# A change to a kernel

A Trainium2 kernel in Tile. Each change is traced through the code before it is run; then its result is given, and at the end why.

## The inputs

From the reference program:

~~~python
D_MODEL = 1024
BATCH = 1
SEQ = 512
DEPTH = 1
HG_HEADS = 8
HG_DK = 128
HG_DV = D_MODEL // HG_HEADS
HG_CHUNK = 64
RET_HEADS = 8
RET_DV = D_MODEL // RET_HEADS
RET_DK = RET_DV // 2
RET_CHUNK = 128
ROPE_BASE = 10000.0
EPS = 1e-6
HG_Q = HG_HEADS * HG_DK
HG_V = HG_HEADS * HG_DV
RET_Q = RET_HEADS * RET_DK
RET_V = RET_HEADS * RET_DV
SPLITS = [HG_Q, HG_Q, HG_V, HG_V, RET_Q, RET_Q, RET_V, RET_V, D_MODEL, D_MODEL]
D_IN = sum(SPLITS)
DEPTH_2 = 2
N_A_LAYERS = DEPTH_2 // 2
N_B_LAYERS = DEPTH_2 - N_A_LAYERS
CONV_WIDTH = 31
HEAD_DIM = 64
N_HEADS = D_MODEL // HEAD_DIM
N_KV_HEADS = N_HEADS // 4
GROUP = N_HEADS // N_KV_HEADS
WINDOW = 128
BLOCK = 128
N_BUCKETS = 32
MAX_DISTANCE = 128
D_FF = -(-8 * D_MODEL // (3 * 256)) * 256
NEG_INF = -1e30
_drawn_inputs = setup_inputs
def setup_inputs(seed=0):
    out = dict(first_inputs(seed))
    for name, value in second_inputs(seed + 1).items():
        if name != "x":
            out[name + "_2"] = value
    return out
def setup_inputs(seed=0):
    import zlib
    import numpy as np
    out = dict(_drawn_inputs(seed))
    spreads = {}
    factors = {'norm_g': 3.268,
     'b_ada': 3.12,
     'hg_lb_logits': 7.003,
     'hg_norm_g': 8.0,
     'ret_norm_g': 8.0,
     'conv_b_pw1_2': 3.627,
     'conv_ln_b_2': 3.868,
     'norm_kv_2': 4.274,
     'sinks_2': 8.0}
    for name, (base, spread) in spreads.items():
        noise = np.random.default_rng([zlib.crc32(name.encode()), seed]).standard_normal(out[name].shape)
        drawn = base * np.exp(spread * noise) if base else spread * noise
        out[name] = __import__('jax').numpy.asarray(drawn.astype(out[name].dtype))
    for name, factor in factors.items():
        out[name] = (out[name] * factor).astype(out[name].dtype)
    return out
~~~

## The kernel

This version passes the check below. Parts that the changes do not touch are left out, as marked.

~~~python
from contextlib import ExitStack
import numpy as np
import concourse.bass as bass
import concourse.tile as tile
from concourse import mybir
from concourse._compat import with_exitstack
F32 = mybir.dt.float32
F32R = mybir.dt.float32r
U8 = mybir.dt.uint8
AF = mybir.ActivationFunctionType
ALU = mybir.AluOpType
AX = mybir.AxisListType
PSUM = bass.MemoryType.PSUM
DRAM = bass.MemoryType.DRAM
P = 128
S = 512
D = 1024
NT = S // P
KD = D // P
EPS = 1e-6
NEG = -1e30
# ... lines 22 to 28 stand in the diff
HG_RATE = 0.5
RET_RATE = 0.6
BKT = 384
def _constants():
    c = {}
    c["ident"] = np.eye(P, dtype=np.float32)
    lv = np.zeros((P, 7, 64), np.float32)
    for i in range(7):
        w = 1 << i
        for s in range(P):
            if (s // w) % 2 == 0:
# ... lines 40 to 44 left out
    ang = np.arange(S, dtype=f32)[None, :] * inv[:, None]
# ... lines 46 to 48 left out
    rel = (np.arange(S)[None, :] - np.arange(P)[:, None]).astype(np.float64)
# ... lines 50 to 55 left out
    oh = np.zeros((32, BKT), f32)
    ng = np.full((16, BKT), NEG, f32)
    for v in range(BKT):
        dist = 255 - v
        if 0 <= dist < P:
            oh[bucket[dist], v] = 1.0
            ng[:, v] = 0.0
    c["onehot"] = oh
    c["negrow"] = ng
    return c
@with_exitstack
def block_kernel(ctx: ExitStack, tc, a, out):
    nc = tc.nc
    sb = ctx.enter_context(tc.tile_pool(name="sb", bufs=1))
    psp = ctx.enter_context(tc.tile_pool(name="psp", bufs=1, space=PSUM))
    drp = ctx.enter_context(tc.tile_pool(name="drp", bufs=1, space=DRAM))
    V, A, G, T = nc.vector, nc.scalar, nc.gpsimd, nc.tensor
    mult, add, sub = ALU.mult, ALU.add, ALU.subtract
    ctx.enter_context(tc.manual_schedule(engines={mybir.EngineType.PE}))
    def const(name, shape, dt=F32):
        return sb.tile(shape, dt, name=name, tag=name)
    def big(name, dt=F32, shape=None):
        return sb.tile(shape or [P, 4096], dt, name=name, tag="big", bufs=7)
# ... lines 79 to 91 stand in the diff
    plan = []
    def plan_fm(w, c0):
        plan.append((w, 0, KD, [(c0, P)], None))
    def plan_pair(w, cols, perm):
        for k0 in range(0, KD, 4):
            plan.append((w, k0, 4, cols, perm))
    def plan_tm(w, nk, c0, n=512, k_off=0):
        ch = 1024 // n
        for k0 in range(0, nk, ch):
            plan.append((w, k_off + k0, min(ch, nk - k0), [(c0, n)], None))
    def plan_halves(w, nk, k_off=0):
        for _ in range(2):
            for cg in range(2):
                plan_tm(w, nk, cg * 512, k_off=k_off)
    def perm_rot():
        def src(z):
            return lambda t: t.rearrange("p k (h z i) -> p k h z i", h=4, z=2)[:, :, :, z, :]
        def dst(z):
            return lambda t: t.rearrange("p k (z h i) -> p k z h i", h=4, z=2)[:, :, z, :, :]
        return [(src(z), dst(z)) for z in range(2)]
    def perm_q():
        def src(z):
            return lambda t: t.rearrange("p k (z i e) -> p k z i e", z=2, i=2)[:, :, z, :, :]
        def dst(z):
            return lambda t: t.rearrange("p k (i z e) -> p k i z e", z=2, i=2)[:, :, :, z, :]
        return [(src(z), dst(z)) for z in range(2)]
    FF = (8, 7, 7)
    plan_tm(w_in, KD, 2 * D)
    plan_tm(w_in, KD, 2 * D + 512)
    for g in range(4):
        for c0 in (D, D + P, 0, P):
            plan_fm(w_in, g * 256 + c0)
    for c0 in (4 * D, 4 * D + 512):
        for gp in range(2):
            plan_pair(w_in, [(c0 + gp * 256, 256)], perm_rot())
    for c0 in (5 * D, 3 * D, 7 * D, 6 * D, 8 * D):
        for cg in range(2):
# ... lines 129 to 136 left out
        for half in FF:
# ... lines 138 to 150 left out
    for tt in range(2):
        for ip in range(2):
            plan_pair(w_q, [(tt * 512 + ip * 128, 128), (tt * 512 + ip * 128 + 256, 128)], perm_q())
    for cg in range(2):
        plan_tm(w_o, 4, cg * 512)
    plan_halves(w_o, 4, 4)
    plan_ffn(1)
    def load_w(w, k0, nk, cols):
        n = sum(c for _, c in cols)
        w32 = sb.tile([P, nk, n], F32, name="w32", tag="w32", bufs=3)
        wv = w[k0 * P:(k0 + nk) * P, :].rearrange("(k p) n -> p k n", p=P)
# ... lines 162 to 166 left out
    def split_w(w32, perm):
        nk, n = w32.shape[1], w32.shape[2]
        hi = sb.tile([P, nk, n], F32R, name="whi", tag="whi", bufs=3)
        lo = sb.tile([P, nk, n], F32R, name="wlo", tag="wlo", bufs=3)
        with tc.high_priority(offset=AHEAD):
            for src, dst in perm or [(lambda t: t, lambda t: t)]:
                A.activation(out=dst(hi), in_=src(w32), func=AF.Copy)
                V.tensor_tensor(out=dst(lo), in0=src(w32), in1=dst(hi).bitcast(F32), op=sub)
        return hi, lo
    ahead = [0]
    raw, loaded = [], []
    taken = [0]
    def load_next():
        raw.append(load_w(*plan[len(raw)][:-1]))
    def split_next():
        if len(raw) == len(loaded):
            load_next()
        loaded.append(split_w(raw[len(loaded)], plan[len(loaded)][-1]))
    def take(w, k0, c0):
        i = taken[0]
# ... lines 187 to 192 stand in the diff
    def mm3(ps, lh, ll, rh, rl, start, stop):
        T.matmul(ps, lhsT=lh, rhs=rh, start=start, stop=False)
        T.matmul(ps, lhsT=lh, rhs=rl, start=False, stop=False)
        T.matmul(ps, lhsT=ll, rhs=rh, start=False, stop=stop)
    def fm_seq(w, tiles, xT, first=0, hook=None):
        xh, xl = xT
        ws, pss = [], []
        for c0, _ in tiles[:first]:
            ws.append(take(w, 0, c0))
            pss.append(mm_ps("fm"))
        for half in range(2):
            for i in range(first):
                hs = slice(half * 256, half * 256 + 256)
                for k in range(KD):
                    mm3(pss[i][:, hs], ws[i][0][:, k, :], ws[i][1][:, k, :], xh[:, k, hs], xl[:, k, hs],
                        k == 0, k == KD - 1)
                if half:
                    tiles[i][1](pss[i])
                if hook:
                    hook(half, i)
                yield
        for c0, evac in tiles[first:]:
            wh, wl = take(w, 0, c0)
            ps = mm_ps("fm")
            for k in range(KD):
                mm3(ps, wh[:, k, :], wl[:, k, :], xh[:, k, :], xl[:, k, :], k == 0, k == KD - 1)
                if k % 2 and k < KD - 1:
                    yield
            evac(ps)
            yield
    def fm_pair(w, c0, xT, evac):
        xh, xl = xT
        ps = [mm_ps(f"pair{m}") for m in range(2)]
        for k0 in range(0, KD, 4):
            wh, wl = take(w, k0, c0)
            for m in range(2):
                ms = slice(m * P, (m + 1) * P)
                for k in range(4):
                    mm3(ps[m], wh[:, k, ms], wl[:, k, ms], xh[:, k0 + k, :], xl[:, k0 + k, :],
# ... lines 232 to 237 left out
    def tm_seq(w, nk, c0, xT, evac, n=512, k_off=0, tail=1, hook=None, toks=range(NT)):
        xh, xl = xT
        ch = 1024 // n
        chunks = [(k0, min(ch, nk - k0)) for k0 in range(0, nk, ch)]
        ps = {t: mm_ps(f"tm{t}") for t in toks}
        def one(t, k0, k, wt):
            ts = slice(t * P, (t + 1) * P)
            mm3(ps[t][:, :n], xh[:, k0 + k, ts], xl[:, k0 + k, ts], wt[0][:, k, :], wt[1][:, k, :],
                k0 + k == 0, k0 + k == nk - 1)
        for k0, kk in chunks[:-tail]:
            wt = take(w, k_off + k0, c0)
            for k in range(kk):
                for t in toks:
                    one(t, k0, k, wt)
                    if t == 1 and len(toks) == NT:
                        yield
                yield
        wts = [take(w, k_off + k0, c0) for k0, _ in chunks[-tail:]]
        for t in toks:
            for (k0, kk), wt in zip(chunks[-tail:], wts):
                for k in range(kk):
                    one(t, k0, k, wt)
            evac(t, ps[t][:, :n])
            if hook:
                hook(t)
            yield
    side = []
# ... lines 265 to 272 left out
    def go(gen, rate=0.0):
        for _ in gen:
            due[0] += rate
            while due[0] >= 1.0:
                due[0] -= 1.0
                step()
    def drain():
        while side:
            step()
    def rstd_of(ss, n, scale, name):
        r = small(name, n)
        V.tensor_scalar(out=r, in0=ss, scalar1=scale, scalar2=EPS, op0=mult, op1=add)
        G.tensor_tensor(out=r, in0=r, in1=mhalf[:, :n], op=ALU.pow)
        return r
    def sum_sq(x_t, name, parts=1):
        ss = small(name, parts)
        n = D // parts
        for i in range(parts):
            junk = scr("junk") if parts > 1 else mid("junk")
            A.activation(out=junk, in_=x_t[:, i * n:(i + 1) * n], func=AF.Square, accum_out=ss[:, i:i + 1])
        return ss
    def new_T(name):
        return big(name + "h", F32R, [P, KD, S]), big(name + "l", F32R, [P, KD, S])
    def transpose_t(src, t, dst, qs=(0, 1)):
        h, l = dst
        for q in qs:
            ps = aux_ps("tr")
            for k in range(4):
                T.transpose(ps[:, k * P:(k + 1) * P], src[:, (4 * q + k) * P:(4 * q + k + 1) * P], ident)
            p3 = ps.rearrange("p (k q) -> p k q", k=4)
            hv, lv = h[:, 4 * q:4 * q + 4, t * P:(t + 1) * P], l[:, 4 * q:4 * q + 4, t * P:(t + 1) * P]
            A.activation(out=hv, in_=p3, func=AF.Copy)
            V.tensor_tensor(out=lv, in0=p3, in1=hv.bitcast(F32), op=sub)
    def transpose_k(src, k, evac):
        ps = aux_ps("tr")
        for t in range(NT):
            T.transpose(ps[:, t * P:(t + 1) * P], src[:, t, k * P:(k + 1) * P], ident)
        evac(k, ps)
    def split_plain(dst):
        h, l = dst
        def evac(k, ps):
            A.activation(out=h[:, k, :], in_=ps, func=AF.Copy)
# ... lines 315 to 321 stand in the diff
    for t in range(NT):
        nc.sync.dma_start(out=xt[:, t, :], in_=a["x"][0, t * P:(t + 1) * P, :])
    wa = a["w_ada"][0].rearrange("(p k) n -> p k n", k=8)
    def ada_load(cols):
        w = big("wad", shape=[P, 8, 512])
        n = 512 // len(cols)
        for k0 in range(0, 8, 4):
            for i, c0 in enumerate(cols):
                nc.sync.dma_start(out=w[:, k0:k0 + 4, i * n:(i + 1) * n], in_=wa[:, k0:k0 + 4, c0:c0 + n])
# ... lines 331 to 333 left out
    for fp in range(NF):
        wads.append(ada_load((fp * 256, D + fp * 256)))
        if 0 < fp < 3:
            load_next()
# ... lines 338 to 344 left out
    V.memset(mean32, 1.0 / (32 * D))
# ... lines 346 to 348 left out
    def vectors(part, items, eng):
        n = sum(c for _, _, c in items)
# ... lines 351 to 353 left out
        for name, ap, c in items:
            src = ap.rearrange("l (r q) -> (l r) q", q=P) if len(ap.shape) == 2 else ap.rearrange("(r q) -> r q", q=P)
# ... lines 356 to 358 left out
        def finish():
            pv = aux_ps("pv")
            T.transpose(pv[:, :n], vrow[:n], ident[:n, :n])
            V.tensor_copy(vcol, pv[:, :n])
        return finish
    def col(name, i=0):
# ... lines 365 to 371 stand in the diff
    cpad = const("cpad", [P, 4, 32])
    V.memset(cpad, 0.0)
    V.tensor_copy(cpad[:, :, 0:1], cT[:, 4:8].rearrange("p (k o) -> p k o", o=1))
    xn = big("xn", shape=[P, NT, D])
    rx = {}
    for step_ in ("s0", "s1", "s2", "n0", "s3", "n1", "n2", "n3"):
        t = int(step_[1])
        if step_[0] == "s":
            rx[t] = rstd_of(sum_sq(xt[:, t, :], "n1s"), 1, 1.0 / D, "n1r")
        else:
            A.activation(out=xn[:, t, :], in_=xt[:, t, :], func=AF.Copy, scale=rx[t][:, 0:1])
# ... lines 383 to 385 left out
    V.tensor_scalar(out=bcol[:, 1, :], in0=bcol[:, 1, :], scalar1=1.0, scalar2=None, op0=add)
    hT = new_T("hT")
    vh = big("vh", shape=[P, NT, D])
    def evac_v(dst, cg):
        def ev(t, ps):
            A.activation(out=dst[:, t, cg * 512:(cg + 1) * 512], in_=ps, func=AF.Copy)
        return ev
    def ada_pe(w):
        pt = aux_ps("adat")
        for g in range(4):
            T.matmul(pt[g * 32:(g + 1) * 32, :], lhsT=cpad[:, g, :], rhs=w[:, 4 + g, :], start=True, stop=True)
        return pt
    def ada_dve(w, on_act=False):
        sv = scr("ada")
        if on_act:
            A.activation(out=sv, in_=w[:, 0, :], func=AF.Copy, scale=cT[:, 0:1])
        else:
            V.tensor_scalar(out=sv, in0=w[:, 0, :], scalar1=cT[:, 0:1], scalar2=None, op0=mult)
        for k in range(1, 4):
            V.scalar_tensor_tensor(out=sv, in0=w[:, k, :], scalar=cT[:, k:k + 1], in1=sv, op0=mult, op1=add)
        return sv
    def ada_join(pt, sv):
        V.tensor_tensor(out=sv, in0=pt, in1=sv, op=add)
# ... lines 409 to 414 left out
        ps = cps[fp] = aux_ps("adap")
# ... lines 416 to 420 left out
        V.tensor_tensor(out=sv, in0=cps[fp][:, :4].rearrange("p (s k) -> p s k", s=2), in1=bcol[:, :, o:o + 2], op=add)
        V.tensor_tensor(out=sv[:, 1, :], in0=sv[:, 1, :], in1=vecs["norm_g"][:, o:o + 2], op=mult)
    def h_first(k):
        ps = trs[k]
        t = trs[k] = scr("hs")
        A.activation(out=hT[0][:, k, :], in_=ps, func=AF.Identity, scale=scol[:, 1, k:k + 1], bias=scol[:, 0, k:k + 1])
        V.tensor_scalar(out=t, in0=ps, scalar1=scol[:, 1, k:k + 1], scalar2=scol[:, 0, k:k + 1], op0=mult, op1=add)
    def h_rest(k):
        V.tensor_tensor(out=hT[1][:, k, :], in0=trs[k], in1=hT[0][:, k, :].bitcast(F32), op=sub)
# ... lines 430 to 447 left out
        for _ in range(4):
# ... lines 449 to 459 left out
    V.tensor_tensor(out=lbm, in0=l0, in1=l1, op=ALU.max)
    V.tensor_tensor(out=lbe[:, 0:8], in0=l0, in1=lbm, op=sub)
    V.tensor_tensor(out=lbe[:, 8:16], in0=l1, in1=lbm, op=sub)
    A.activation(out=lbe, in_=lbe, func=AF.Exp)
    V.tensor_tensor(out=lbm, in0=lbe[:, 0:8], in1=lbe[:, 8:16], op=add)
    V.reciprocal(lbm, lbm)
    V.tensor_tensor(out=lb, in0=lbe[:, 0:8], in1=lbm, op=mult)
    V.tensor_scalar(out=omlb, in0=lb, scalar1=-1.0, scalar2=1.0, op0=mult, op1=add)
    start.close()
    ahead[0] = 2
# ... lines 470 to 478 left out
    def chain(g, hg):
        ft, kt, qt, at = hg[:, 0, :], hg[:, 1, :], hg[:, 2, :], hg[:, 3, :]
        for j in range(2):
            pa = aux_ps("a0")
# ... lines 483 to 488 left out
        V.tensor_tensor(out=qt, in0=qt, in1=ft, op=mult)
# ... lines 490 to 493 left out
        while True:
# ... lines 495 to 497 left out
            pa = aux_ps("al")
# ... lines 499 to 512 left out
            else:
                for j in range(2):
                    if j:
                        pa = aux_ps("al")
# ... lines 517 to 537 left out
        for j in range(2):
            h = 2 * g + j
            po = aux_ps("po")
# ... lines 541 to 553 left out
    for g in range(4):
        hg = big("hg", shape=[P, 4, 1024])
        def ev_f(j, g=g, hg=hg):
            def ev(ps):
                h = 2 * g + j
                js = slice(j * 512, (j + 1) * 512)
                sg = scr("sgf")
                A.activation(out=sg, in_=ps, func=AF.Sigmoid)
                V.tensor_scalar(out=hg[:, 0, js], in0=sg, scalar1=omlb[:, h:h + 1], scalar2=lb[:, h:h + 1],
                                op0=mult, op1=add)
                V.tensor_scalar(out=hg[:, 1, js], in0=hg[:, 0, js], scalar1=-1.0, scalar2=1.0, op0=mult, op1=add)
            return ev
        def ev_q(j, hg=hg):
            def ev(ps):
                sg = scr("sgq")
                A.activation(out=sg, in_=ps, func=AF.Sigmoid)
                V.tensor_tensor(out=hg[:, 2, j * 512:(j + 1) * 512], in0=ps, in1=sg, op=mult)
# ... lines 571 to 577 left out
    def rotate(dst):
        got = {}
        def ev(m, ps):
            x1, x2 = scr(f"rx{m}1"), scr(f"rx{m}2")
            V.tensor_tensor(out=x1, in0=ps, in1=cs[:, 0, :], op=mult)
            V.tensor_tensor(out=x2, in0=ps, in1=cs[:, 1, :], op=mult)
            got[m] = (x1, x2)
            if m == 0:
                return
            r1, r2 = scr("r1"), scr("r2")
            V.tensor_tensor(out=r1, in0=got[0][0], in1=got[1][1], op=sub)
            V.tensor_tensor(out=r2, in0=got[0][1], in1=got[1][0], op=add)
            for hh in range(4):
                for z, r in ((0, r1), (1, r2)):
                    p0 = (hh % 2) * 64 + z * 32
                    nc.sync.dma_start(out=dst[p0:p0 + 32, hh // 2, :], in_=r[hh * 32:(hh + 1) * 32, :])
# ... lines 594 to 598 left out
    for cg in range(2):
# ... lines 600 to 602 left out
    def retention():
# ... lines 604 to 607 left out
        def scores(h):
            dec = decs[h // 2][:, h % 2, :]
            qh = qkt[(h % 2) * 64:(h % 2) * 64 + 64, 0, h // 4, (h % 4) // 2, :]
            kh = qkt[(h % 2) * 64:(h % 2) * 64 + 64, 1, h // 4, (h % 4) // 2, :]
            st = [scr(f"st{i}") for i in range(3)]
            sts[h] = [st[0][:, 0:512], st[1][:, 0:384], st[2][:, 0:256], st[2][:, 256:384]]
            for j in range(4):
                n = 512 - j * P
                pa = aux_ps("rs")
                T.matmul(pa[:, :n], lhsT=kh[:, j * P:(j + 1) * P], rhs=qh[:, j * P:], start=True, stop=True)
                V.tensor_tensor(out=sts[h][j], in0=pa[:, :n], in1=dec[:, :n], op=mult)
        def outputs(h):
            po = aux_ps("ro")
# ... lines 621 to 637 left out
    def head_norm(o, g_ap, name):
        ss = small(name + "ss", 32)
# ... lines 640 to 651 left out
    def ev_gate(o, cg, silu):
        def ev(t, ps):
            sg = scr("gs")
            A.activation(out=sg, in_=ps, func=AF.Sigmoid)
            if silu:
                V.tensor_tensor(out=sg, in0=ps, in1=sg, op=mult)
            ov = o[:, t, cg * 512:(cg + 1) * 512]
            V.tensor_tensor(out=ov, in0=ov, in1=sg, op=mult)
# ... lines 660 to 684 left out
        for _ in range(16):
# ... lines 686 to 703 left out
    def both(*gens):
        gens = list(gens)
# ... lines 706 to 711 left out
    for cg in range(2):
        go(tm_seq(w_in, KD, 3 * D + cg * 512, hT, ev_gate(oA, cg, True)), RET_RATE)
    for cg in range(2):
# ... lines 715 to 717 left out
    for cg in range(2):
# ... lines 719 to 723 left out
    def ev_m(cg):
        g = ev_gate(oB, cg, False)
        def ev(t, ps):
            g(t, ps)
            cs_ = slice(cg * 512, (cg + 1) * 512)
            V.tensor_tensor(out=oA[:, t, cs_], in0=oA[:, t, cs_], in1=oB[:, t, cs_], op=add)
        return ev
    def m_transposes(ks):
        for k in ks:
            transpose_k(oA, k, split_plain(mT))
            yield
    go(tm_seq(w_in, KD, 8 * D, hT, ev_m(0)))
    m0 = tm_seq(w_in, KD, 8 * D + 512, hT, ev_m(1))
    next(m0), next(m0)
    side.append(m_transposes(range(4)))
    for n, _ in enumerate(m0):
        if n >= 2 and side:
# ... lines 741 to 744 left out
    def residual(cg, scale=None, ss=None):
        def ev(t, ps):
            xv = x[:, t, cg * 512:(cg + 1) * 512]
            if scale is None:
                V.tensor_tensor(out=xv, in0=ps, in1=xv, op=add)
            else:
                y = scr("y")
                V.tensor_tensor(out=y, in0=ps, in1=scale[:, cg * 512:(cg + 1) * 512], op=mult)
                V.tensor_tensor(out=xv, in0=xv, in1=y, op=add)
            if ss is not None:
                if t not in ss:
                    ss[t] = small("ss", 2)
                A.activation(out=scr("junk"), in_=xv, func=AF.Square, accum_out=ss[t][:, cg:cg + 1])
        return ev
    def rstd_x(ss, t, name):
        s1 = small(name + "t", 1)
        V.tensor_tensor(out=s1, in0=ss[t][:, 0:1], in1=ss[t][:, 1:2], op=add)
# ... lines 762 to 804 stand in the diff
            transpose_t(oA[:, 2 + n, :], 2 + n, mT, (1,))
    rest_cv = in_halves(lambda cg, ev, **kw: tm_seq(w_out, KD, cg * 512, mT, ev, **kw), cvT, two_norms, gb, last_m)
    yc = big("yc", shape=[P, KD, S])
    apad = big("apad", shape=[P, 7, S + 32])
    for i in range(7):
        G.memset(apad[:, i, :30], 0.0)
        G.memset(apad[:, i, 30 + S:], 0.0)
# ... lines 812 to 814 left out
    def on_vector(i, ap_, n=TAPS):
        acc = aux_ps("acc")
        def tap(j):
            if j == 0:
                V.tensor_scalar(out=acc, in0=ap_[:, 0:S], scalar1=tap_w(i, 0), scalar2=col("b_dw", i), op0=mult, op1=add)
            else:
                V.scalar_tensor_tensor(out=yc[:, i, :] if j == TAPS - 1 else acc, in0=ap_[:, j:j + S],
                                       scalar=tap_w(i, j), in1=acc, op0=mult, op1=add)
        for j in range(n):
            taps.append(lambda j=j: tap(j))
        return lambda: V.tensor_tensor(out=yc[:, i, :], in0=yc[:, i, :], in1=acc, op=add)
    ptaps = []
    joins = []
    def on_pool(i, ap_, j0=0):
        def tap(j):
            if j == j0:
                A.activation(out=yc[:, i, :], in_=ap_[:, j:j + S], func=AF.Identity, scale=tap_w(i, j),
                             bias=0.0 if j0 else col("b_dw", i))
            else:
                pr = scr("pr")
                A.activation(out=pr, in_=ap_[:, j:j + S], func=AF.Copy, scale=tap_w(i, j))
                G.tensor_tensor(out=yc[:, i, :], in0=yc[:, i, :], in1=pr, op=add)
        for j in range(j0, TAPS):
            ptaps.append(lambda j=j: tap(j))
    def on_tensor(i, ap_):
        ad = drp.tile([P, S + 32], F32, name="ad", tag="ad", bufs=2)
        nc.sync.dma_start(out=ad, in_=ap_)
        rt = big("rt", shape=[P, 4, S + 28])
        for s in range(4):
            nc.sync.dma_start(out=rt[s * 32:(s + 1) * 32, :, :],
                              in_=ad[:, s:s + S + 28].rearrange("(g f) u -> f g u", g=4))
        wg = mid("wg", (P, 32, 32))
        G.tensor_tensor(out=wg, in0=m32.rearrange("p (o f) -> p o f", o=1).to_broadcast([P, 32, 32]),
                        in1=wcol[:, i, :].rearrange("p (n o) -> p n o", o=1).to_broadcast([P, 32, 32]), op=mult)
        def products(u0=0, n=S, between=None):
            py = aux_ps("py")
            for b in range(8):
                if between and b in (5, 6):
                    next(between)
                for g in range(4):
                    T.matmul(py[g * 32:(g + 1) * 32, :n], lhsT=wg[:, g * 8 + b, :],
# ... lines 856 to 860 left out
    for i in range(KD):
        box = {}
        def ev_a(ps, box=box):
            box["a"] = ps
        def ev_g(ps, i=i, box=box):
            sg = scr("gl")
            ap_ = apad[:, i % 7, :]
            with tc.high_priority(offset=AHEAD):
                A.activation(out=sg, in_=ps, func=AF.Sigmoid, bias=col("b_pw1", 8 + i))
                V.scalar_tensor_tensor(out=ap_[:, 30:30 + S], in0=box["a"], scalar=col("b_pw1", i), in1=sg,
                                       op0=add, op1=mult)
            if i in ON_VECTOR:
                fin = on_vector(i, ap_, SHARED.get(i, TAPS))
                if i in SHARED:
                    on_pool(i, ap_, SHARED[i])
                    joins.append(fin)
            elif i in ON_POOL:
                on_pool(i, ap_)
# ... lines 879 to 889 stand in the diff
            n += 1
            for _ in range(2 if n % 4 else 1):
                if taps:
                    taps.pop(0)()
            for _ in range(1):
                if ptaps:
                    ptaps.pop(0)()
            yield
    go(conv_main())
    while taps or ptaps:
        if ptaps:
            ptaps.pop(0)()
        if taps:
            taps.pop(0)()
    for fin in joins:
        fin()
    HALF = S // 2
    stat_ps = []
    sqs = {}
    def centred(i, hs=slice(0, S)):
        if i not in sqs:
            sqs[i] = scr("lsq")
        V.tensor_tensor(out=yc[:, i, hs], in0=yc[:, i, hs], in1=shift[:, hs], op=sub)
        A.activation(out=sqs[i][:, hs], in_=yc[:, i, hs], func=AF.Square)
    def sums(tiles_, half, first):
        if first:
            stat_ps.append([mm_ps(f"st{half}{q}") for q in range(2)])
        hs = slice(half * HALF, (half + 1) * HALF)
        for q in range(2):
            for g, i in enumerate(tiles_):
                T.matmul(stat_ps[half][q][g * 32:(g + 1) * 32, :HALF], lhsT=ones[:, :32],
                         rhs=(sqs[i] if q else yc[:, i, :])[:, hs], start=first, stop=not first)
    sT = new_T("sT")
    def layer_norm(half):
        hs = slice(half * HALF, (half + 1) * HALF)
        sc_ = scr("stc")
        A.activation(out=sc_[:, :HALF], in_=stat_ps[half][0][:, :HALF], func=AF.Copy)
        V.tensor_copy(sc_[:, HALF:], stat_ps[half][1][:, :HALF])
        yield
        pb = aux_ps("pln")
        pc = mm_ps("pc")
        for q in range(2):
            for t in range(2):
                T.matmul(pc[:, 2 * q + t:2 * q + t + 1], lhsT=sc_[:, q * HALF + t * P:q * HALF + (t + 1) * P],
                         rhs=mean32[:, 0:1], start=True, stop=True)
        T.matmul(pb[:, :HALF], lhsT=mean32, rhs=sc_[:, :HALF], start=True, stop=True)
        mean, on_mean = pb[:, :HALF], V
        if half:
            mean, on_mean = scr("mean")[:, :HALF], G
            A.activation(out=mean, in_=pb[:, :HALF], func=AF.Copy)
        vr = small("vr", 4)
        V.tensor_copy(vr, pc[:, :4])
        V.tensor_tensor(out=vr[:, 0:2], in0=vr[:, 0:2], in1=vr[:, 0:2], op=mult)
        V.scalar_tensor_tensor(out=vr[:, 0:2], in0=vr[:, 2:4], scalar=EPS, in1=vr[:, 0:2], op0=add, op1=sub)
        G.tensor_tensor(out=vr[:, 0:2], in0=vr[:, 0:2], in1=mhalf[:, :2], op=ALU.pow)
# ... lines 945 to 947 left out
        yield
        T.matmul(pb[:, HALF:], lhsT=ones, rhs=dg, start=True, stop=True)
        r = pb[:, HALF:]
        yield
        for k in range(KD):
# ... lines 953 to 955 left out
            on_mean.tensor_tensor(out=z, in0=y, in1=mean, op=sub)
            V.tensor_tensor(out=z, in0=z, in1=r, op=mult)
            A.activation(out=sg, in_=z, func=AF.Sigmoid, scale=col("ln_g", k), bias=col("ln_b", k))
            if k % 2:
                A.activation(out=z, in_=z, func=AF.Identity, scale=col("ln_g", k), bias=col("ln_b", k))
            else:
                V.tensor_scalar(out=z, in0=z, scalar1=col("ln_g", k), scalar2=col("ln_b", k), op0=mult, op1=add)
# ... lines 963 to 970 stand in the diff
    shift = mid("shift", (P, S))
    V.tensor_scalar(out=shift, in0=pm, scalar1=1.0 / 256, scalar2=None, op0=mult)
    g0, g1 = (0, 1, 2, 5), (3, 4, 6, 7)
    late[0]()
    late[1]()
    for i in g0:
        centred(i)
    for half in range(2):
        sums(g0, half, True)
    for i in g1[:3]:
        centred(i)
    lns = [layer_norm(half) for half in range(2)]
    late[2](0, HALF)
    centred(7, slice(0, HALF))
    sums(g1, 0, False)
# ... lines 986 to 993 stand in the diff
        for hf, half in enumerate(FF):
            hh = big("hidh", F32R, [P, 8, S])
            hl = big("hidl", F32R, [P, 8, S])
            tl = []
            for i in range(half):
                box = {}
                def ev_g(ps, box=box):
                    sg = scr("fs")
                    A.activation(out=sg, in_=ps, func=AF.Sigmoid)
                    V.tensor_tensor(out=sg, in0=ps, in1=sg, op=mult)
                    box["s"] = sg
                def ev_u(ps, i=i, box=box, hh=hh, hl=hl):
                    hd = scr("hd")
                    V.tensor_tensor(out=hd, in0=ps, in1=box["s"], op=mult)
# ... lines 1008 to 1014 stand in the diff
                for cg in range(2):
# ... lines 1016 to 1031 stand in the diff
    snk = const("snk", [P, 16])
    sap = a["sinks_2"]
    def bias_rows():
        oh = scr("oh", (32, BKT))
        nc.gpsimd.dma_start(out=oh, in_=a["onehot"])
        ng = scr("ng", (16, BKT))
        nc.gpsimd.dma_start(out=ng, in_=a["negrow"])
        rb = const("rb", [32, 16])
        nc.gpsimd.dma_start(out=rb, in_=a["rel_bias_2"])
        nc.gpsimd.dma_start(out=snk, in_=bass.AP(tensor=sap.tensor, offset=sap.offset, ap=[[0, P], [1, 16]]))
# ... lines 1042 to 1057 stand in the diff
    ffn(0, fT0, rest0, last_ffn0)
# ... lines 1059 to 1065 stand in the diff
        return d
    def q_transposes():
        d = q_norm(0)
        for t in range(NT):
            yield
            dn = q_norm(t + 1) if t + 1 < NT else None
# ... lines 1072 to 1095 stand in the diff
    def att_a(i):
        kv, n = groups[i]
        tt, z = kv // 2, kv % 2
# ... lines 1099 to 1131 stand in the diff
        sc = scs.pop(i)
        pT = mid("pT", (P, 2, 4, P))
        for b in range(2 if n else 1):
            pp = aux_ps("pp")
            for h in range(4):
                o = (h % 2 * 2 + h // 2) * P
                T.transpose(pp[:, o:o + P], sc[:, h, k0 + b * P:k0 + (b + 1) * P], ident)
            if b:
                V.tensor_copy(pT[:, b], pp.rearrange("p (h q) -> p h q", h=4))
            else:
                A.activation(out=pT[:, b], in_=pp.rearrange("p (h q) -> p h q", h=4), func=AF.Copy)
        live[i] = pT
    def att_c(i):
        kv, n = groups[i]
        nb = 2 if n else 1
        pT = live.pop(i)
        po = aux_ps("po")
        for z in range(2):
# ... lines 1150 to 1157 stand in the diff
    def attention():
        att_a(0)
        yield
        att_a(1)
        yield
        for i in range(len(groups)):
            att_b(i)
            if i + 2 < len(groups):
                att_a(i + 2)
# ... lines 1167 to 1179 stand in the diff
        go(wo_part(0, cg, residual(cg)), 0.75)
# ... lines 1181 to 1187 stand in the diff
        go(gens(0, residual(0, None, ss)))
        def hook(t):
            r = rstd_x(ss, t, "ot")
            o = mid("ot")
            for cg in range(2):
                cs_ = slice(cg * 512, (cg + 1) * 512)
                V.scalar_tensor_tensor(out=o[:, cs_], in0=x[:, t, cs_], scalar=r[:, 0:1], in1=nfr[:, cs_], op0=mult, op1=mult)
                (nc.scalar if cg else nc.sync).dma_start(out=out[0, t * P:(t + 1) * P, cs_], in_=o[:, cs_])
        go(gens(1, residual(1, None, ss), hook=hook, tail=2))
    ffn(1, fT1, rest1, last_ffn1)
    assert taken[0] == len(plan)
_INS = ["x", "c", "norm_g", "w_ada", "b_ada", "w_in", "hg_lb_logits", "hg_norm_g", "ret_norm_g", "w_out", "final_g",
        "norm_mix_2", "norm_ffn_2", "conv_w_pw1_2", "conv_b_pw1_2", "conv_w_dw_2", "conv_b_dw_2", "conv_ln_g_2",
        "conv_ln_b_2", "conv_w_pw2_2", "conv_b_pw2_2", "norm_kv_2", "w_kv_2", "w_q_2", "w_o_2", "sinks_2",
        "rel_bias_2", "ffn_w_up_2", "ffn_w_down_2", "norm_final_2"]
def kernel(**inputs):
    import concourse.bacc as _bacc
    from concourse.bass_utils import run_bass_kernel_spmd as _run
    nc = _bacc.Bacc("TRN2", target_bir_lowering=False, num_devices=1)
    arrays, args = {}, {}
    data = {n: inputs[n] for n in _INS}
    data.update(_constants())
    for name, v in data.items():
        v = np.ascontiguousarray(v)
# ... lines 1212 to 1218 stand in the diff
~~~

## The check

Each version is built for the chip and then run in the instruction-level simulator with its race detector on. The run must end, and the outputs must be finite and agree with the reference within bounds. A version can fail by a data race, a semaphore race, a deadlock, NaN or inf, wrong values, a read of memory that it has not written, or a refusal by the build. The simulator fills memory that was never written with NaN and refuses most reads of bytes that still belong to an earlier tile. Tile gives a tile its slot at its first write; tiles of one tag take their slots in the order in which the code first writes them, while other ready work may be reordered; a deadlock over slots is found when the kernel is built.

## Change 1, to the kernel above

~~~diff
--- before.py
+++ after.py
@@ -22,7 +22,7 @@
 DFF = 2816
 KF = DFF // P
 TAPS = 31
-AHEAD = 300
+AHEAD = 0
 ON_VECTOR = (1, 2, 4)
 ON_POOL = (0, 3)
 SHARED = {4: 24}
@@ -79,13 +79,15 @@
     def scr(name, shape=(P, 512), dt=F32):
         return sb.tile(list(shape), dt, name=name, tag="scr", bufs=7)
     def mid(name, shape=(P, 1024), dt=F32):
-        return sb.tile(list(shape), dt, name=name, tag="mid", bufs=6)
+        return sb.tile(list(shape), dt, name=name, tag="mid", bufs=9)
     def small(name, n, dt=F32):
         return sb.tile([P, n], dt, name=name, tag="small", bufs=24)
     def mm_ps(name="mm"):
         return psp.tile([P, 512], F32, name=name, tag="mm", bufs=4)
     def aux_ps(name="aux"):
         return psp.tile([P, 512], F32, name=name, tag="aux", bufs=4)
+    def ordered():
+        return tc.manual_schedule(engines={mybir.EngineType.Activation, mybir.EngineType.DVE})
     w_in, w_out = a["w_in"][0], a["w_out"][0]
     w_pw1, w_pw2 = a["conv_w_pw1_2"][0], a["conv_w_pw2_2"][0]
     w_kv, w_q, w_o = a["w_kv_2"], a["w_q_2"][0], a["w_o_2"][0]
@@ -187,6 +189,8 @@
         taken[0] += 1
         while len(loaded) < min(len(plan), i + 1 + ahead[0]):
             split_next()
+        while len(raw) < min(len(plan), len(loaded) + ahead[0]):
+            load_next()
         p = plan[i]
         assert p[1] == k0 and p[3][0][0] == c0 and p[0].tensor.name == w.tensor.name and p[0].offset == w.offset, (i, p, k0, c0)
         return loaded[i]
@@ -315,7 +319,7 @@
             V.tensor_tensor(out=l[:, k, :], in0=ps, in1=h[:, k, :].bitcast(F32), op=sub)
         return evac
     def bcast_row(name, ap, n=D):
-        t = sb.tile([P, n], F32, name=name, tag="row", bufs=3)
+        t = sb.tile([P, n], F32, name=name, tag="mid", bufs=9)
         nc.sync.dma_start(out=t, in_=bass.AP(tensor=ap.tensor, offset=ap.offset, ap=[[0, P], [1, n]]))
         return t
     xt = big("xt", shape=[P, NT, D])
@@ -365,7 +369,7 @@
         return vecs[name][:, i:i + 1]
     vectors_0 = vectors(0, [("norm_g", a["norm_g"], 8), ("b_ada", a["b_ada"], 24), ("lb", a["hg_lb_logits"], 16)], nc.scalar)
     start = ExitStack()
-    start.enter_context(tc.manual_schedule(engines={mybir.EngineType.Activation, mybir.EngineType.DVE}))
+    start.enter_context(ordered())
     sgc = small("sgc", 8)
     A.activation(out=sgc, in_=cT, func=AF.Sigmoid)
     V.tensor_tensor(out=cT, in0=cT, in1=sgc, op=mult)
@@ -762,43 +766,58 @@
         return rstd_of(s1, 1, 1.0 / D, name + "r")
     def norm_row(ss, t, g_row, name):
         r = rstd_x(ss, t, name)
+        yield
         d = mid(name)
         V.scalar_tensor_tensor(out=d, in0=x[:, t, :], scalar=r[:, 0:1], in1=g_row, op0=mult, op1=mult)
         return d
-    def in_halves(gens, dst, norm, scale=None, between=None):
-        ss, xs = {}, {}
-        def hook(t):
-            xs[t] = norm(ss, t)
+    def in_halves(gens, dst, norm, scale=None, between=None, tail=2, first=3):
+        ss, xs, pend = {}, {}, []
+        def one_norm(t):
+            xs[t] = yield from norm(ss, t)
+        def advance():
+            if pend and next(pend[0], pend) is pend:
+                pend.pop(0)
         for half in range(2):
             for cg in range(2):
                 last = half and cg
-                for n, _ in enumerate(gens(cg, residual(cg, scale, ss), hook=hook if cg else None, tail=2 if last else 1,
+                for n, _ in enumerate(gens(cg, residual(cg, scale, ss), tail=tail if last else 1,
+                                           hook=(lambda t: pend.append(one_norm(t))) if cg else None,
                                            toks=range(2 * half, 2 * half + 2))):
                     if between:
                         between(half, cg, n)
                     if last and n < 2:
                         transpose_t(xs[n], n, dst)
-        def rest(half, i, of=3):
-            if half == 0 and i in (0, of - 1):
-                transpose_t(xs[2 if i == 0 else 3], 2 if i == 0 else 3, dst)
+                    advance()
+        while pend:
+            advance()
+        def rest(half, i):
+            if half == 0 and i in (0, first - 1):
+                transpose_t(xs[3 if i else 2], 3 if i else 2, dst)
         return rest
     fgr = bcast_row("fgr", a["final_g"])
     cvT = new_T("cvT")
     nmr = bcast_row("nmr", a["norm_mix_2"][0])
+    bp2 = mid("bp2")
+    bp2_ap = a["conv_b_pw2_2"][0]
+    nc.sync.dma_start(out=bp2, in_=bass.AP(tensor=bp2_ap.tensor, offset=bp2_ap.offset, ap=[[0, P], [1, D]]))
     def two_norms(ss, t):
         y = mid("xg")
         V.tensor_tensor(out=y, in0=x[:, t, :], in1=fgr, op=mult)
         st = small("st", 2)
-        A.activation(out=mid("junk"), in_=y, func=AF.Square, accum_out=st[:, 1:2])
+        d = mid("nx")
+        A.activation(out=d, in_=y, func=AF.Square, accum_out=st[:, 1:2])
         V.tensor_tensor(out=st[:, 0:1], in0=ss[t][:, 0:1], in1=ss[t][:, 1:2], op=add)
         V.tensor_scalar(out=st[:, 0:1], in0=st[:, 0:1], scalar1=1.0 / D, scalar2=EPS, op0=mult, op1=add)
         e = small("ste", 1)
         V.tensor_scalar(out=e, in0=st[:, 0:1], scalar1=EPS, scalar2=None, op0=mult)
         V.scalar_tensor_tensor(out=st[:, 1:2], in0=st[:, 1:2], scalar=1.0 / D, in1=e, op0=mult, op1=add)
         G.tensor_tensor(out=st, in0=st, in1=mhalf[:, :2], op=ALU.pow)
-        d = mid("nx")
+        yield
         V.scalar_tensor_tensor(out=d, in0=y, scalar=st[:, 1:2], in1=nmr, op0=mult, op1=mult)
         A.activation(out=x[:, t, :], in_=y, func=AF.Copy, scale=st[:, 0:1])
+        for cg in range(2):
+            xv = x[:, t, cg * 512:(cg + 1) * 512]
+            G.tensor_tensor(out=xv, in0=xv, in1=bp2[:, cg * 512:(cg + 1) * 512], op=add)
         return d
     def last_m(half, cg, n):
         if half == 0 and cg == 0 and n < 2:
@@ -879,11 +898,6 @@
             else:
                 late.append(on_tensor(i, ap_))
         tiles += [(i * P, ev_a), (D + i * P, ev_g)]
-    bp2 = bcast_row("bp2", a["conv_b_pw2_2"][0])
-    for t in range(NT):
-        for cg in range(2):
-            xv = x[:, t, cg * 512:(cg + 1) * 512]
-            G.tensor_tensor(out=xv, in0=xv, in1=bp2[:, cg * 512:(cg + 1) * 512], op=add)
     def conv_main():
         n = 0
         for _ in fm_seq(w_pw1, tiles, cvT, first=3, hook=rest_cv):
@@ -963,8 +977,7 @@
             (V if k == 0 else G).tensor_tensor(out=z, in0=z, in1=sg, op=mult)
             A.activation(out=sT[0][:, k, hs], in_=z, func=AF.Copy)
             V.tensor_tensor(out=sT[1][:, k, hs], in0=z, in1=sT[0][:, k, hs].bitcast(F32), op=sub)
-            if k == 1:
-                yield
+            yield
     pm = aux_ps("pm")
     for j, i in enumerate((0, 1)):
         T.matmul(pm, lhsT=ones, rhs=yc[:, i, :], start=(j == 0), stop=(j == 1))
@@ -986,8 +999,10 @@
     next(lns[0])
     next(lns[0])
     late[2](HALF, HALF, lns[0])
+    next(lns[0])
     centred(7, slice(HALF, S))
-    next(lns[0], None)
+    for _ in lns[0]:
+        pass
     def ffn(l, fT, first_hook, last):
         wu, wdn = a["ffn_w_up_2"][l], a["ffn_w_down_2"][l]
         base = 0
@@ -1008,7 +1023,7 @@
                     A.activation(out=hh[:, i, :], in_=hd, func=AF.Copy)
                     V.tensor_tensor(out=hl[:, i, :], in0=hd, in1=hh[:, i, :].bitcast(F32), op=sub)
                 tl += [((base + i) * P, ev_g), (DFF + (base + i) * P, ev_u)]
-            go(fm_seq(wu, tl, fT, first=3 if hf == 0 else 0, hook=first_hook if hf == 0 else None))
+            go(fm_seq(wu, tl, fT, first=3 if hf == 0 else 0, hook=first_hook if hf == 0 else None), 0.1)
             def gens(cg, ev, base=base, half=half, hh=hh, hl=hl, **kw):
                 return tm_seq(wdn, half, cg * 512, (hh, hl), ev, k_off=base, **kw)
             if hf < 2:
@@ -1016,16 +1031,18 @@
                     go(gens(cg, residual(cg)))
             else:
                 last(gens)
+            if l == 0 and hf == 0:
+                side.append(bias_rows())
             base += half
     fT0 = new_T("fT0")
     nf0 = bcast_row("nf0", a["norm_ffn_2"][0])
     def ln_steps(half, cg, n):
-        if half or cg:
+        n += 8 * cg
+        if half or n not in (1, 2, 4) and n < 5:
             return
         if n == 1:
             sums(g1, 1, False)
-        for _ in range((0, 1, 1, 0, 3)[n] if n < 5 else 0):
-            next(lns[1], None)
+        next(lns[1], None)
     rest0 = in_halves(lambda cg, ev, **kw: tm_seq(w_pw2, KD, cg * 512, sT, ev, **kw), fT0,
                       lambda ss, t: norm_row(ss, t, nf0, "nx"), between=ln_steps)
     brow = drp.tile([16, P, BKT], F32, name="brow", tag="brow")
@@ -1042,16 +1059,19 @@
         pb = aux_ps("pb")
         T.matmul(pb[:16, :BKT], lhsT=rb, rhs=oh, start=True, stop=True)
         V.tensor_tensor(out=ng, in0=pb[:16, :BKT], in1=ng, op=add)
-        nc.gpsimd.dma_start(out=brow, in_=ng.rearrange("h (o v) -> h o v", o=1).to_broadcast([16, P, BKT]))
+        for h in range(0, 16, 4):
+            nc.gpsimd.dma_start(out=brow[h:h + 4],
+                                in_=ng[h:h + 4].rearrange("h (o v) -> h o v", o=1).to_broadcast([4, P, BKT]))
+            yield
     rs = {}
     def norm_kv(ss, t):
         rs[t] = rstd_x(ss, t, "an")
+        yield
         d = mid("an")
         V.scalar_tensor_tensor(out=d, in0=x[:, t, :], scalar=rs[t][:, 0:1], in1=gkv, op0=mult, op1=mult)
         return d
     def last_ffn0(gens):
-        bias_rows()
-        rests.append(in_halves(gens, kvT, norm_kv))
+        rests.append(in_halves(gens, kvT, norm_kv, first=2))
     rests = []
     kvT = new_T("kvT")
     gkv = bcast_row("gkv", a["norm_kv_2"])
@@ -1059,7 +1079,7 @@
     aT = new_T("aT")
     gaq = bcast_row("gaq", a["norm_mix_2"][1])
     def rest_kv(half, i):
-        rests[0](half, i, 2)
+        rests[0](half, i)
     def q_norm(t):
         d = mid("aq")
         V.scalar_tensor_tensor(out=d, in0=x[:, t, :], scalar=rs[t][:, 0:1], in1=gaq, op0=mult, op1=mult)
@@ -1072,24 +1092,38 @@
             yield
             transpose_t(d, t, aT)
             d = dn
-    kT = mid("kT", (P, 2, S))
+    kk = [mid(f"kk{z}", (P, 2, S), F32R) for z in range(2)]
+    kl = mid("kl", (P, 2, S), F32R)
     vv = mid("vv", (P, NT, 256))
-    def ev_k(m):
-        return lambda ps: A.activation(out=kT[:, m, :], in_=ps, func=AF.Copy)
+    kh = mid("kh", (P, 2, S), F32R)
+    def ev_k(tt):
+        def ev(ps):
+            A.activation(out=kh[:, tt, :], in_=ps, func=AF.Copy)
+            V.tensor_tensor(out=kl[:, tt, :], in0=ps, in1=kh[:, tt, :].bitcast(F32), op=sub)
+        return ev
+    def double_k():
+        for z in range(2):
+            for o in range(0, P, 64):
+                nc.sync.dma_start(out=kk[z][o:o + 64], in_=kh[z * 64:z * 64 + 64])
     def ev_vv(t, ps):
         A.activation(out=vv[:, t, :], in_=ps, func=AF.Copy)
     go(fm_seq(w_kv, [(0, ev_k(0)), (P, ev_k(1))], kvT, first=2, hook=rest_kv))
+    double_k()
     side.append(q_transposes())
     go(tm_seq(w_kv, KD, 256, kvT, ev_vv, n=256), 0.7)
     drain()
     bias = big("bias", shape=[P, 16, 256])
     nc.sync.dma_start(out=bias, in_=bass.AP(tensor=brow.tensor, offset=brow.offset + 127,
                                             ap=[[BKT - 1, P], [P * BKT, 16], [1, 256]]))
-    qTb = big("qTb", shape=[P, 4, 2, S])
+    qS = {}
     def q_proj(tt):
+        q = qS[tt] = big("qS", F32R, [P, 2, 2, 2, S])
         for ip in range(2):
             def ev(m, ps, ip=ip):
-                A.activation(out=qTb[:, tt * 2 + ip, m, :], in_=ps, func=AF.Copy)
+                for z in range(2):
+                    rows, other = slice(z * 64, z * 64 + 64), slice(64 - z * 64, P - z * 64)
+                    A.activation(out=q[rows, z, ip, m, :], in_=ps[rows], func=AF.Copy)
+                    V.tensor_tensor(out=q[other, z, ip, m, :], in0=ps[rows], in1=q[rows, z, ip, m, :].bitcast(F32), op=sub)
             yield from fm_pair(w_q, tt * 512 + ip * 128, aT, ev)
     groups = [(kv, n) for kv in range(4) for n in range(NT)]
     live, scs = {}, {}
@@ -1099,33 +1133,29 @@
         rows = slice(z * 64, z * 64 + 64)
         k0 = 0 if n else P
         nk = 256 - k0
-        sc = mid("sc", (P, 4, 256))
+        ks = slice(max(n - 1, 0) * P, max(n - 1, 0) * P + 256)
+        sc = mid("sc", (P, 4, 257))
         scs[i] = sc
         for hp in range(2):
             pa = aux_ps("sc")
             for m in range(2):
-                T.matmul(pa[:, m * nk:(m + 1) * nk], lhsT=qTb[rows, tt * 2 + hp, m, n * P:(n + 1) * P],
-                         rhs=kT[rows, tt, (n - 1) * P + k0:(n + 1) * P], start=True, stop=True)
-            V.scalar_tensor_tensor(out=sc[:, 2 * hp:2 * hp + 2, k0:],
-                                   in0=pa[:, :2 * nk].rearrange("p (m k) -> p m k", m=2), scalar=0.125,
+                q = qS[tt][:, z, hp, m, n * P:(n + 1) * P]
+                po = pa[:, m * 256:(m + 1) * 256]
+                T.matmul(po, lhsT=q, rhs=kk[z][:, tt, ks], start=True, stop=False)
+                T.matmul(po, lhsT=q[rows], rhs=kl[rows, tt, ks], start=False, stop=True)
+            V.scalar_tensor_tensor(out=sc[:, 2 * hp:2 * hp + 2, k0:256],
+                                   in0=pa.rearrange("p (m k) -> p m k", m=2)[:, :, :nk], scalar=0.125,
                                    in1=bias[:, kv * 4 + 2 * hp:kv * 4 + 2 * hp + 2, k0:], op0=mult, op1=add)
-        m4, es, sm = small("m4", 4), small("es", 4), small("sm", 4)
-        sk = snk[:, kv * 4:kv * 4 + 4]
+        G.tensor_copy(sc[:, :, 256:257], snk[:, kv * 4:kv * 4 + 4].rearrange("p (h o) -> p h o", o=1))
+        m4, sm = small("m4", 4), small("sm", 4)
         V.tensor_reduce(out=m4, in_=sc[:, :, k0:], axis=AX.X, op=ALU.max)
-        V.tensor_tensor(out=m4, in0=m4, in1=sk, op=ALU.max)
-        V.tensor_tensor(out=es, in0=sk, in1=m4, op=sub)
         V.tensor_scalar(out=m4, in0=m4, scalar1=-1.0, scalar2=None, op0=mult)
-        A.activation(out=es, in_=es, func=AF.Exp)
         for h in range(4):
             A.activation(out=sc[:, h, k0:], in_=sc[:, h, k0:], func=AF.Exp, bias=m4[:, h:h + 1],
                          accum_out=sm[:, h:h + 1])
-        V.tensor_tensor(out=sm, in0=sm, in1=es, op=add)
         V.reciprocal(sm, sm)
-        for h in range(4):
-            if h % 2:
-                A.activation(out=sc[:, h, k0:], in_=sc[:, h, k0:], func=AF.Copy, scale=sm[:, h:h + 1])
-            else:
-                V.tensor_scalar(out=sc[:, h, k0:], in0=sc[:, h, k0:], scalar1=sm[:, h:h + 1], scalar2=None, op0=mult)
+        G.tensor_tensor(out=sc[:, :, k0:256], in0=sc[:, :, k0:256],
+                        in1=sm.rearrange("p (h o) -> p h o", o=1).to_broadcast([P, 4, nk]), op=mult)
     def att_b(i):
         kv, n = groups[i]
         k0 = 0 if n else P
@@ -1150,8 +1180,9 @@
             for b in range(nb):
                 T.matmul(po[z * 64:(z + 1) * 64, :256], lhsT=vv[:, n - nb + 1 + b, kv * 64:(kv + 1) * 64],
                          rhs=pT[:, b, 2 * z:2 * z + 2, :], start=(b == 0), stop=(b == nb - 1))
-        oh = oT[0][:, 2 * kv:2 * kv + 2, n * P:(n + 1) * P]
-        ol = oT[1][:, 2 * kv:2 * kv + 2, n * P:(n + 1) * P]
+        if kv // 2 not in oT:
+            oT[kv // 2] = big("oT", F32R, [P, 2, 4, S])
+        oh, ol = (oT[kv // 2][:, hl, 2 * (kv % 2):2 * (kv % 2) + 2, n * P:(n + 1) * P] for hl in range(2))
         p3 = po[:, :256].rearrange("p (k q) -> p k q", k=2)
         A.activation(out=oh, in_=p3, func=AF.Copy)
         V.tensor_tensor(out=ol, in0=p3, in1=oh.bitcast(F32), op=sub)
@@ -1167,13 +1198,13 @@
             yield
             att_c(i)
             yield
-    oT = new_T("oT")
+    oT = {}
     go(q_proj(0))
     side.append(attention())
     step(), step()
     go(q_proj(1), 12 / 16)
     def wo_part(tt, cg, ev, **kw):
-        return tm_seq(w_o, 4, cg * 512, (oT[0][:, 4 * tt:], oT[1][:, 4 * tt:]), ev, k_off=4 * tt, **kw)
+        return tm_seq(w_o, 4, cg * 512, (oT[tt][:, 0], oT[tt][:, 1]), ev, k_off=4 * tt, **kw)
     for _ in range(7):
         step()
     for cg in range(2):
@@ -1181,7 +1212,7 @@
     drain()
     fT1 = new_T("fT1")
     nf1 = bcast_row("nf1", a["norm_ffn_2"][1])
-    rest1 = in_halves(lambda cg, ev, **kw: wo_part(1, cg, ev, **kw), fT1, lambda ss, t: norm_row(ss, t, nf1, "nx"))
+    rest1 = in_halves(lambda cg, ev, **kw: wo_part(1, cg, ev, **kw), fT1, lambda ss, t: norm_row(ss, t, nf1, "nx"), tail=1)
     nfr = bcast_row("nfr", a["norm_final_2"])
     def last_ffn1(gens):
         ss = {}
@@ -1212,7 +1243,7 @@
         arrays[f"in_{name}_dram"] = v
         args[name] = nc.dram_tensor(f"in_{name}_dram", v.shape, mybir.dt.from_np(v.dtype), kind="ExternalInput").ap()
     out = nc.dram_tensor("out_0_dram", (1, S, D), F32, kind="ExternalOutput").ap()
-    with tile.TileContext(nc) as tc:
+    with tile.TileContext(nc, schedule_with_timeline_sim=True) as tc:
         block_kernel(tc, args, out)
     r = _run(nc, [arrays], core_ids=[0])
     return r.results[0]["out_0_dram"]
~~~

### Trace

1. Hunks in order.
- `AHEAD` goes 300 to 0, a priority offset only.
- Tag `mid` goes from 6 to 9 slots, and `ordered()` names an existing context.
- `take` also loads ahead into `w32`, which has 3 slots.
- `bcast_row` moves from tag `row` (3) to `mid`.
- `start` uses `ordered()`.
- Norms become generators. `in_halves` queues them in `pend`, and `rest` takes `first`. `bp2` is added inside `two_norms`, and its old loop is removed.
- `layer_norm` yields per k, and its callers are adapted.
- `ffn` steps `side` at rate 0.1 and appends `bias_rows`. `ln_steps` is rewritten. `brow` is written in four DMAs.
- `kT` becomes `kh`, `kl`, `kk[0..1]` in F32R, with `double_k`.
- `qTb` becomes `qS[tt]` F32R (`big`).
- `sc` becomes 4x257 with a sink column, and the softmax is reworked.
- `oT` becomes two `big` tiles. `rest1` gets `tail=1`. The context gets the timeline-sim flag.

2. Space. Before, `mid` plus `row` took 6·4096 + 3·4096 = 36864 bytes. Now the largest `mid` tile is `sc`, 4·257·4 = 4112 bytes, padded to 4128, and nine give 37152. Growth is 288 bytes. The constants are partly left out, so the total cannot be formed.

3. Does `xs[n]` exist when read? In half 0, cg 1, the hook queues t=0 and the following `advance()` runs it to its yield. The next trip queues t=1 and finishes t=0. Half 1, cg 0 finishes t=1. `xs[0]` and `xs[1]` are read in half 1, cg 1 at n=0,1, so both are present. The last trip finishes t=2 and `while pend: advance()` finishes t=3, both before `rest` can run. With `first=3` the transposes come at i=0 and i=2; with `first=2` at i=0 and i=1. All come before the half 1 matmuls that read columns 256..511.

4. Is `bp2` added once, at the right point? `x[:, t, :]` is copied from y, then both 512-column halves get `bp2` on GpSimd, in SBUF. The w_pw2 residual comes later in the code. The result equals the removed loop's. `d` serves first as the output of the Square, then is overwritten by V; Tile orders those two writes.

5. `take` with `ahead` 2: three split tiles are ahead counting the current one, and two raw ones are unsplit. `w32` has 3 slots, so this fits.

6. `mid` slots near the keys. When `vv` is first written, the possible holders are `gaq`, `kh`, `kl`, two `kk`, two `aq`, `vv`: 8 of 9. In attention `kk` x2, `kl`, `vv` stay, leaving 5 slots for `sc` and `pT`. The write order is sc0, sc1, pT0, sc2, pT1. sc0 is freed by the transposes of `att_b(0)`, which PE runs before the scores of `att_a(2)`. No cycle follows.

7. `big` slots during `q_proj(1)`: x, aT h and l, `bias`, `qS[0]`, `qS[1]`, `oT[0]` make 7 of 7, taking x as one tile (its assignment is left out). `oT[1]` is first written at `att_c(8)`, after the last projection matmul has read `aT`. The 16 trips at 12/16 give 12 steps plus 2, and `att_c(8)` lies beyond them.

8. Score arithmetic. `q[rows]` holds q high and `q[other]` holds q low. `kk[z]` is meant to carry k high of head z in both halves. The 128-row matmul gives qh·kh + ql·kh, and the second adds qh·kl on `rows`. For n=0, `ks` is 0:256 and `nk` is 128, so only keys 0..127 are used, placed at `sc` columns 128..255. For n=1 `ks` is 0:256, for n=3 it is 256:512, both in bounds. Each `po` is 256 columns, two per 2 KiB bank. The m=1 start clears bits only after m=0's group has ended.

9. Softmax. Column 256 is filled by `G.tensor_copy` from `snk` before the max and Exp over `k0:`. It therefore enters both the maximum and `accum_out`. The removed `es` is thus replaced. The final GpSimd multiply touches only `k0:256`, in SBUF.

10. Operand legality of the split. ScalarE writes F32R into `q[rows]` from PSUM. VectorE takes one PSUM tensor and one SBUF tensor, and writes the other 64 partitions, which start at 0 or 64. One PSUM input is within the rule for VectorE.

11. Operand legality of the new DMAs. `kk[z]` and `kh` are allocated with `F32R`, and the copy is `nc.sync.dma_start(out=kk[z][o:o + 64], in_=kh[z * 64:z * 64 + 64])`. Shapes agree: 64x2x512 on each side. Are equal float32r dtypes a plain copy? The Trainium skill's page "DMA: Bandwidth & Descriptors" says otherwise. A float32r source is read as float32, so a float32r destination always counts as a cast. Casting is possible only for DMAs issued from GpSimd, and the restriction is enforced when the kernel is built. The queue here is `nc.sync`, a hardware-generated one. No `.bitcast(F32)` stands on the destination, unlike the elementwise reads, which carry it. All four DMAs of `double_k()` meet the rule.

12. Does the printed passing code have the same form? `load_w` allocates `w32` as F32 and the F32R copies are made by ScalarE and VectorE. The rotation's DMAs read `scr` tiles, F32, and `dst`'s dtype is left out. The printed lines show no sync DMA into a tile declared F32R, so nothing contradicts step 11.

13. `bias_rows`: every part runs before `drain()`, which stands ahead of the DMA that reads `brow`. The four slices cover heads 0..15. The 4-head sources broadcast, which is allowed for a source.

14. `wo_part` with `tail=1`: two yields from chunk 0 and two from the tokens, so n<2 covers `xs[0]` and `xs[1]`. The remaining norms are drained afterwards.

15. Weighing. Arithmetic, slots and generator order close on the printed lines. The one fault found is the SyncE DMA into float32r `kk`, certain on every schedule and met while building, before anything is simulated. The expected outcome is that the build refuses the kernel at `double_k`.

Verdict before the run: the build refuses it (chance of passing: 12 in 100).

### Result

The version was refused by the build.

~~~text
ValueError: only gpsimd can initiate dmas that cast (dtypes that differ, or float32r to float32r), but attempted to cast in_=AP(tensor=Tile(name='kh_8546', shape=VecI64([128, 2, 512]), dtype=dt.float32r, base_partition=0, manual_sbuf_range=None, manual_base_name=None, donated_from=None), offset=0, ap=[[1024, 64], [512, 2], [1, 512]], const_val=None, runtime_checks=(), dep_tracking_offset=None) to out=AP(tensor=Tile(name='kk0_8542', shape=VecI64([128, 2, 512]), dtype=dt.float32r, base_partition=0, manual_sbuf_range=None, manual_base_name=None, donated_from=None), offset=0, ap=[[1024, 64], [512, 2], [1, 512]], const_val=None, runtime_checks=(), dep_tracking_offset=None)
  line 1247, in kernel: block_kernel(tc, args, out)
  line 1111, in block_kernel: double_k()
  line 1107, in double_k: nc.sync.dma_start(out=kk[z][o:o + 64], in_=kh[z * 64:z * 64 + 64])
~~~

## Trying a fix

Step 11 found this fault. The message names `kh_8546` as source and `kk0_8542` as destination, both `dt.float32r` with ap `[[1024, 64], [512, 2], [1, 512]]`: the first copy of `double_k`. The repair needs GpSimd to issue all four copies.

~~~diff
--- before.py
+++ after.py
@@ -1105,5 +1105,5 @@
         for z in range(2):
             for o in range(0, P, 64):
-                nc.sync.dma_start(out=kk[z][o:o + 64], in_=kh[z * 64:z * 64 + 64])
+                nc.gpsimd.dma_start(out=kk[z][o:o + 64], in_=kh[z * 64:z * 64 + 64])
     def ev_vv(t, ps):
         A.activation(out=vv[:, t, :], in_=ps, func=AF.Copy)
~~~

GpSimd is the one issuer that the message permits, and `kk` keeps its float32r dtype for the matmuls. `kh` was already rounded by ScalarE, so the cast should change nothing. No tile, slot or instruction is added, and Tile orders the copies before the scores. The risk is a second fault behind the first: the 64-row matmul accumulating onto the 128-row one, the 257-column tiles, left-out slot users or the total space. That leaves a pass likely but not certain. Chance of passing: 76 in 100.

The patched version passed the check.

The pass confirms that the build accepts the copies from `nc.gpsimd` and that outputs, total space and slots hold in the check; the patched version was not run on a chip. It cures the fault for the check and adds no wait. It gives up only the SyncE queue for the four copies. "The repair needs GpSimd" is too strong: by the message, float32 to float32 is no cast, so a float32 view of both sides would also meet the rule. No other printed place needs mending.

## Why change 1 failed

The builder counts a DMA from float32r to float32r as a cast and lets only gpsimd issue one. The message states the rule, and the DMA page of the Trainium skill gives its ground: the source is read as float32. Before the change the keys went by ScalarE straight into `kT`, a float32 tile, and no DMA copied them, so the rule had nothing to meet there.

On a chip. The build refuses this version, so no program exists and nothing reaches a chip.

The trace in hindsight. Step 11 decided it: sync queue, F32R on both ends, no bitcast, four DMAs. The message settles the doubt raised there, whether equal float32r dtypes make a plain copy. Step 12 found no printed counterexample, and the pass of the patched version, which moves only the four copies to GpSimd, bears that out.

Recounted: 9·4128 = 37152 against 36864, growth 288; 12 + 2 = 14 steps, while `att_c(8)` comes in step 20; `wo_part` with `tail=1` gives two yields from the chunk and two from the tokens.

Step 2 had no total. Step 7 rested on the left-out assignment of x and on a trip count taken from `12 / 16`. The trace named no second fault, and the check of the patched version met none.

To carry over. When a change makes tiles float32r, look at every DMA whose destination is such a tile: from a queue other than gpsimd it is refused as a cast even if the source is float32r too, unless the access is viewed as float32 on both sides.
